# A change to a kernel

A Trainium2 kernel in raw Bass. Each change is traced through the code before it is run; then its result is given, and at the end why.

## The inputs

From the reference program:

~~~python
D_MODEL = 1024
BATCH = 1
SEQ = 256
DEPTH = 2
N_MIXERS = 4
EPS = 1e-6
Q_BLOCK = 128
CHUNK = 128
MLA_HEADS = 8
MLA_NOPE = 128
MLA_ROPE = 64
MLA_V = 128
MLA_Q_LORA = 384
MLA_KV_LORA = 256
ROPE_THETA = 10000.0
DIFF_HEADS = 8
DIFF_HD = D_MODEL // (2 * DIFF_HEADS)
MLSTM_HEADS = 8
MLSTM_QK = D_MODEL // 2 // MLSTM_HEADS
MLSTM_V = D_MODEL // MLSTM_HEADS
RET_HEADS = D_MODEL // 256
RET_QK = 256
RET_V = 2 * D_MODEL // RET_HEADS
FFN_HIDDEN = 2816
CONV_W = 3
DEPTH_2 = 1
ATT_HEADS = 8
ATT_HEAD_DIM = 128
ATT_WIDTH = ATT_HEADS * ATT_HEAD_DIM
MOBA_BLOCK = 256
MOBA_TOPK = 3
Q_CHUNK = 128
ROPE_THETA_2 = 500000.0
ROPE_DIM = ATT_HEAD_DIM // 4
GDN_HEADS = 8
GDN_KDIM = 128
GDN_VDIM = 128
GDN_KWIDTH = GDN_HEADS * GDN_KDIM
GDN_VWIDTH = GDN_HEADS * GDN_VDIM
CONV_WIDTH = 4
GDN_CHUNK = 64
NEG = -1e30
IN_COLS = int(sum(IN_SPLITS))
IN_OFFSETS = [int(o) for o in np.cumsum(IN_SPLITS)[:-1]]
_drawn_inputs = setup_inputs
def setup_inputs(seed=0):
    out = dict(first_inputs(seed))
    for name, value in second_inputs(seed + 1).items():
        if name != "x":
            out[name + "_2"] = value
    return out
def setup_inputs(seed=0):
    import zlib
    import numpy as np
    out = dict(_drawn_inputs(seed))
    spreads = {}
    factors = {'ffn_conv_b': 3.934, 'diff_subln_g': 4.383, 'gdn_norm_w_2': 3.041, 'post_norm_w_2': 2.798}
    for name, (base, spread) in spreads.items():
        noise = np.random.default_rng([zlib.crc32(name.encode()), seed]).standard_normal(out[name].shape)
        drawn = base * np.exp(spread * noise) if base else spread * noise
        out[name] = __import__('jax').numpy.asarray(drawn.astype(out[name].dtype))
    for name, factor in factors.items():
        out[name] = (out[name] * factor).astype(out[name].dtype)
    return out
~~~

## The kernel

This version passes the check below. Parts that the changes do not touch are left out, as marked.

~~~python
from contextlib import ExitStack
import math
import numpy as np
import concourse.bass as bass
from concourse import mybir
F32 = mybir.dt.float32
F32R = mybir.dt.float32r
ALU = mybir.AluOpType
ACT = mybir.ActivationFunctionType
AX = mybir.AxisListType
P = 128
TOK = 256
NT = TOK // P
D = 1024
KB = D // P
EPS = 1e-6
HEADS = 8
FFN = 2816
FFN_STEPS = FFN // (2 * P)
PAIRS = HEADS // 2
MLA_QL, MLA_KVL, MLA_ROPE, MLA_NOPE = 384, 256, 64, 128
MLA_QB, MLA_KVB = MLA_QL // P, MLA_KVL // P
MLA_SCALE = (MLA_NOPE + MLA_ROPE) ** -0.5
MLA_DOWN = MLA_QL + MLA_KVL + MLA_ROPE
DIFF_SCALE = 64 ** -0.5
LAM_INIT = 0.8 - 0.6 * math.exp(-0.3)
ATT_SCALE = P ** -0.5
# ... lines 28 to 30 left out
    def __init__(self, name, widths, count, gpsimd_low=(), lagging=()):
        self.name, self.widths, self.count, self.gpsimd_low, self.lagging = name, widths, count, gpsimd_low, lagging
        self.base = {}
def phases():
    every = {k: 1024 for k in range(6)}
    four = {k: 1024 for k in range(4)}
    ph = dict(
        down_a=Phase("down_a", {k: MLA_DOWN for k in range(6)}, 1),
        down_b=Phase("down_b", {k: MLA_DOWN for k in range(2)}, 1),
        mla=Phase("mla", {0: MLA_QB * 256, 1: MLA_KVB * 256, 2: 1024}, HEADS, lagging=(2,)),
        ffn0=Phase("ffn0", every, FFN_STEPS, (3,), (5,)),
        diff=Phase("diff", {k: 1024 for k in (2, 0, 1, 3)}, HEADS, (1, 3), (3,)),
        ffn1=Phase("ffn1", every, FFN_STEPS, (3,), (5,)),
# ... lines 44 to 49 left out
    used = dict.fromkeys(range(6), 0)
# ... lines 51 to 57 left out
    ph["att"].after, ph["out"].after = [ph["out"]], []
    return ph
# ... lines 60 to 67 stand in the diff
NVEC = sum(w for _, w in VEC.values())
FIRST_VEC = VEC["conv"][0]
# ... lines 70 to 72 left out
for _n, _w in (("ident", P), ("upper", P), ("strict_lower", P), ("level1", P), ("level1_t", P),
               ("levels", LEVELS * P), ("ones", P), ("causal", 3 * P), ("dist", NT * TOK),
               ("mla_cos", NT * MLA_ROPE), ("mla_sin", NT * MLA_ROPE), ("mla_rot", TOK),
               ("att_cos", NT * 2 * ROT), ("att_sin", NT * 2 * ROT)):
    _const(_n, _w)
NCONST = sum(w for _, w in CONST.values())
def constants():
    c = np.zeros((P, NCONST), np.float32)
    def put(name, a):
        o, w = CONST[name]
        c[:, o:o + w] = np.asarray(a, np.float32).reshape(P, w)
# ... lines 84 to 112 left out
def lay_out(a):
# ... lines 114 to 116 left out
    def put(name, x):
        o, w = VEC[name]
        v[:, o:o + w] = np.asarray(x).reshape(P, w)
# ... lines 120 to 127 stand in the diff
    put("gdn_gain", channels(f["gdn_norm_w_2"][0]))
    put("conv", f["conv_w_2"][0].reshape(4, 3, HEADS, P).transpose(3, 2, 1, 0))
    taps = np.concatenate([f["ffn_conv_w"], f["ffn_conv_b"][:, None]], 1)
    put("ffn_conv", taps.reshape(2, 4, 2, FFN_STEPS, 2, P).transpose(5, 0, 3, 4, 2, 1))
    slopes = 2.0 ** (-8.0 * np.arange(1, HEADS + 1) / HEADS)
    put("slope", np.broadcast_to(-slopes / DIFF_SCALE, (P, HEADS)))
    put("dt", np.broadcast_to(np.repeat(f["dt_bias_2"][0], 2), (P, 16)))
# ... lines 135 to 145 stand in the diff
    down = np.concatenate([f["mla_w_dq"][0], f["mla_w_dkv"][0]], 1).reshape(KB, P, MLA_DOWN)
    chunks("down_a", {k: down[k:k + 1] for k in range(6)})
    chunks("down_b", {k: down[6 + k:7 + k] for k in range(2)})
    def rows(w):
# ... lines 150 to 156 left out
    for layer in range(2):
        up = f["ffn_w_up"][layer].reshape(KB, P, 2, FFN_STEPS, 2, P)
# ... lines 159 to 178 left out
def build(nc, dram, y_out):
    ph = phases()
    ctx = ExitStack()
    scope = [ctx]
    def sb(name, shape, dt=F32):
        return scope[-1].enter_context(nc.sbuf_tensor(name, shape, dt))
# ... lines 185 to 188 left out
    def sem(name):
        return ctx.enter_context(nc.semaphore(name))
    def sems(prefix, names):
        return {n: sem(f"{prefix}_{n}") for n in names.split()}
    raw = [sb(f"raw{k}", [P, 1024]) for k in range(5)]
    high = [sb(f"high{k}", [P, 1024], F32R) for k in range(5)]
    low = [sb(f"low{k}", [P, 1024], F32R) for k in range(5)]
# ... lines 196 to 209 stand in the diff
    open_scope()
    raw.append(sb("raw5", [P, 1024]))
# ... lines 212 to 218 stand in the diff
    def vcol(name, at=0, width=None):
        o, w = VEC[name]
        if isinstance(at, int):
# ... lines 222 to 227 stand in the diff
        return ap.unsqueeze(1).to_broadcast([P, n, ap.shape[1]])
    landed = [sem(f"landed{k}") for k in range(6)]
    high_done = [sem(f"high_done{k}") for k in range(6)]
    low_done = [sem(f"low_done{k}") for k in range(6)]
    used = [sem(f"used{k}") for k in range(6)]
    def load(sp, p, k, i):
        n, w = p.base[k] + i, p.widths[k]
        src = dram[f"w_{p.name}_{k}"]
        if not (isinstance(n, int) and n == 0):
            sp.wait_ge(low_done[k], n)
        at = slice(i * P, (i + 1) * P) if isinstance(i, int) else bass.ds(i * P, P)
# ... lines 239 to 251 left out
    def refill(split, p, k, i):
        if not (isinstance(i, int) and i == p.count - 1):
            return split(p, k, i + 1)
        for q in p.after:
            if k in q.widths:
                return split(q, k, 0)
# ... lines 258 to 264 left out
    def lo_of(eng, is_gpsimd=False):
        return lambda p, k, i: split_low(eng, is_gpsimd, p, k, i)
    def chunk_ready(pe, p, k, i):
        pe.wait_ge(low_done[k], p.base[k] + i + 1)
    def mm3(pe, out, lhs, rhs, start, stop):
        pe.matmul(out, lhs[0], rhs[0], start=start, stop=False)
        pe.matmul(out, lhs[0], rhs[1], start=False, stop=False)
        return pe.matmul(out, lhs[1], rhs[0], start=False, stop=stop)
    def both(h, l, *at):
# ... lines 274 to 296 stand in the diff
        def __call__(self, ins):
            ins.then_inc(self.s, 1)
            self.k += 1
            assert self.k <= self.per
            self.eng.wait_ge(self.s, self.at + self.k)
    def over(eng, count, body, peel_end=1):
        body(0)
        with eng.Fori(1, count - peel_end) as i:
            body(eng.snap(i))
# ... lines 306 to 315 stand in the diff
                act.wait_ge(*turned(bank))
            if p >= banks:
                act.wait_ge(s["xl"], base + p - banks + 1)
            act.activation(h, src, ACT.Copy, scale=gain).then_inc(s["xh"], 1)
    def evac_split_dve(dve, items, base, s):
# ... lines 321 to 393 stand in the diff
        sp.dma_start(vec[:, 0:FIRST_VEC], dram["vec"][:, 0:FIRST_VEC]).then_inc(g["tables"], 16)
    def start_later_sp(sp):
# ... lines 396 to 401 stand in the diff
    ckh, ckl = sb("ckh", [P, MLA_KVB, TOK], F32R), sb("ckl", [P, MLA_KVB, TOK], F32R)
    rope_pad = sb("rope_pad", [P, NT, P])
# ... lines 404 to 409 left out
    oh, ol = sb("oh", [P, TOK], F32R), sb("ol", [P, TOK], F32R)
    def down_pe(pe):
        for b in range(KB):
# ... lines 413 to 419 stand in the diff
                last = mm3(pe, acc[:, 2 + t, 0:320], x, wslot(k, MLA_QL, MLA_DOWN), b == 0, b == KB - 1)
            last.then_inc(used[k], 1)
        pe.wait_ge(m["cn"], 4)
        pe.wait_ge(m["rope_k"], 3)
        for src, bank, half in ((0, 0, 0), (1, 0, 1), (2, 1, 0), (3, 1, 1), (4, 2, 0), (5, 2, 1)):
# ... lines 425 to 427 left out
            if half:
                last.then_inc(m["turned"], 1)
    latent = sb("latent", [P, NT, 5 * P])
    def latent_items():
        def item(src, bank, half):
            h, l, gain = ((cqh, cql, vcol("q_gain", src, 1)) if src < 3 else (ckh, ckl, vcol("kv_gain", src - 3, 1)))
# ... lines 434 to 436 left out
    def down_act(act):
        split = hi_of(act)
# ... lines 439 to 443 left out
        for t in range(NT):
            act.activation(hn[:, t, MLA_QL:MLA_QL + MLA_KVL], acc[:, 2 + t, 0:MLA_KVL], ACT.Square,
                           accum_out=stat[:, 6 + t:7 + t]).then_inc(m["sq"], 1)
# ... lines 447 to 459 left out
    def down_dve(dve):
        split = lo_of(dve)
# ... lines 462 to 464 left out
        dve.tensor_tensor(mean[:, 4:8], stat[:, 4:8], vcol("norm_scale", 0, 4), ALU.mult).then_inc(m["mean"], 1)
        dve.wait_ge(m["mean"], 1)
        dve.tensor_scalar(mean[:, 4:8], mean[:, 4:8], EPS, None, ALU.add).then_inc(m["mean"], 1)
# ... lines 468 to 472 left out
        dve.tensor_tensor(rope_pad[:, :, MLA_ROPE:P], rope_a[:], rope_b[:], ALU.add).then_inc(m["rope_k"], 1)
        dve.wait_ge(m["root"], 1)
        for t in range(NT):
            dve.tensor_scalar(latent[:, t, 0:MLA_QL], acc[:, t, 0:MLA_QL], stat[:, 12 + t:13 + t], None, ALU.mult).then_inc(m["cn"], 1)
            dve.tensor_scalar(latent[:, t, MLA_QL:5 * P], acc[:, 2 + t, 0:MLA_KVL], stat[:, 14 + t:15 + t], None,
                              ALU.mult).then_inc(m["cn"], 1)
        for k in range(2):
            refill(split, ph["down_b"], k, 0)
# ... lines 481 to 486 stand in the diff
        def queries_keys(j):
            chunk_ready(pe, ph["mla"], 0, j)
            chunk_ready(pe, ph["mla"], 1, j)
            if isinstance(j, int) and j == 0:
                pe.wait_ge(m["xl"], 5)
# ... lines 492 to 495 left out
            project_t(pe, W[0][:, TOK:2 * TOK], 1, 256, 0, (ckh, ckl), MLA_KVB).then_inc(m["qk"], 1)
# ... lines 497 to 541 left out
        with pe.Fori(2, HEADS - 1) as r:
            head(pe.snap(r))
# ... lines 544 to 550 stand in the diff
            act.wait_ge(m["qk"], j + 1)
            act.activation(q_sb[:], W[0][:, 0:TOK], ACT.Copy)
            act.activation(k_sb[:], W[0][:, TOK:2 * TOK], ACT.Copy).then_inc(h["qkev"], 1)
        def head(i):
# ... lines 555 to 557 left out
            for t in range(NT):
                last = act.activation(prob[:, t, :], W[2][:, t * TOK:(t + 1) * TOK], ACT.Exp, bias=soft[:, 4 + t:5 + t],
                                      scale=MLA_SCALE, accum_out=soft[:, 8 + t:9 + t])
# ... lines 561 to 577 left out
        split = lo_of(dve)
# ... lines 579 to 605 left out
            dve.tensor_tensor(ol[:], W[3][:, 0:TOK], oh[:], ALU.subtract).then_inc(h["ol"], 1)
# ... lines 607 to 614 left out
    hh = [sb(f"hh{j}", [P, TOK], F32R) for j in range(2)]
    hl = [sb(f"hl{j}", [P, TOK], F32R) for j in range(2)]
    def ffn_pe(pe, layer):
        p = (ph["ffn0"], ph["ffn1"])[layer]
        done = layer * FFN_STEPS
        def up(j, i):
            for gate, bank in ((1, 2 * j), (0, 2 * j + 1)):
                chunk_ready(pe, p, bank, i)
                if not (isinstance(i, int) and i + done == 0):
                    pe.wait_ge(f[j]["g_tap"] if gate else f[j]["v_tap"], 2 * (i + done))
                first = isinstance(i, int) and i == 0 and j == 0 and gate
                project_t(pe, W[bank][:, 0:TOK], bank, arriving=2 * layer + 1 if first else None).then_inc(used[bank], 1)
        def down(j, i, start=False, stop=False):
            chunk_ready(pe, p, 4 + j, i)
            pe.wait_ge(f[j]["hl"], i + done + 1)
            rows_out(pe, 4 + j, hh[j], hl[j], start, stop).then_inc(used[4 + j], 1)
        def step(i):
            up(0, i)
            if not (isinstance(i, int) and i == 0):
# ... lines 634 to 641 stand in the diff
    def ffn_act(act, layer):
        p = (ph["ffn0"], ph["ffn1"])[layer]
        done = layer * FFN_STEPS
        split = hi_of(act)
        def block(j, i, between):
            late = j == 1 and isinstance(i, int) and i == FFN_STEPS - 1
            for value in range(2):
                bank, s = 2 * j + value, f[j]
                act.wait_ge(used[bank], p.base[bank] + i + 1)
                if value and not (isinstance(i, int) and i + done == 0):
                    act.wait_ge(s["h32"], i + done)
                act.activation((cg, cv)[value][j][:], W[bank][:, 0:TOK], ACT.Identity,
                               scale=ffn_taps(layer, i, j, value, 1, 0),
                               bias=ffn_taps(layer, i, j, value, 3, 0)).then_inc((s["g_mid"], s["v_mid"])[value], 1)
                if not late:
                    refill(split, p, bank, i)
            act.wait_ge(f[j]["g_tap"], 2 * (i + done) + 2)
            act.activation(gelu[j][:], cg[j][:], ACT.Gelu_apprx_tanh).then_inc(f[j]["gelu"], 1)
            act.wait_ge(f[j]["h32"], i + done + 1)
            if not (isinstance(i, int) and i + done == 0):
                act.wait_ge(used[4 + j], used_before(i, j))
            act.activation(hh[j][:], h32[j][:], ACT.Copy).then_inc(f[j]["hh"], 1)
            if late:
                for bank in (2 * j, 2 * j + 1):
                    refill(split, p, bank, i)
            between()
        def used_before(i, j):
            return p.base[4 + j] + i
# ... lines 670 to 677 stand in the diff
        p = (ph["ffn0"], ph["ffn1"])[layer]
        done = layer * FFN_STEPS
        split = lo_of(dve)
        def block(j, i):
            last_step = isinstance(i, int) and i == FFN_STEPS - 1
            for value in range(2):
                bank, s = 2 * j + value, f[j]
                mid, tap, c = (s["g_mid"], s["v_mid"])[value], (s["g_tap"], s["v_tap"])[value], (cg, cv)[value][j]
                dve.wait_ge(mid, i + done + 1)
                dve.scalar_tensor_tensor(c[:, 1:TOK], W[bank][:, 0:TOK - 1], ffn_taps(layer, i, j, value, 0, 0),
                                         c[:, 1:TOK], ALU.mult, ALU.add).then_inc(tap, 1)
                dve.wait_ge(tap, 2 * (i + done) + 1)
                dve.scalar_tensor_tensor(c[:, 0:TOK - 1], W[bank][:, 1:TOK], ffn_taps(layer, i, j, value, 2, 0),
                                         c[:, 0:TOK - 1], ALU.mult, ALU.add).then_inc(tap, 1)
                if not (j and last_step):
                    refill(split, p, bank, i)
# ... lines 694 to 703 stand in the diff
            refill(split, p, 4, i)
        over(dve, FFN_STEPS, step)
        refill(split, p, 5, FFN_STEPS - 1)
    def ffn_pool(pool, layer):
        p = (ph["ffn0"], ph["ffn1"])[layer]
        done = layer * FFN_STEPS
        split = lo_of(pool, True)
        def hidden(j, i):
            s = f[j]
            pool.wait_ge(s["gelu"], i + done + 1)
            pool.wait_ge(s["v_tap"], 2 * (i + done) + 2)
# ... lines 715 to 718 left out
            pool.tensor_tensor(hl[j][:], h32[j][:], hh[j][:], ALU.subtract).then_inc(s["hl"], 1)
        def step(i):
            hidden(0, i)
            if not (isinstance(i, int) and i == 0):
                refill(split, p, 5, i - 1)
            refill(split, p, 0, i)
            refill(split, p, 1, i)
            hidden(1, i)
            refill(split, p, 2, i)
            refill(split, p, 3, i)
            refill(split, p, 4, i)
            if isinstance(i, int) and i == FFN_STEPS - 1:
                first_of_next(split, p)
# ... lines 732 to 743 left out
        dve.tensor_scalar(sub[:], vcol("sub_gain"), 1.0 - LAM_INIT, None, ALU.mult)
# ... lines 745 to 755 left out
    def diff_pe(pe):
# ... lines 757 to 760 left out
        def values(j):
# ... lines 762 to 764 left out
            project_t(pe, W[1][:, 0:TOK], 2).then_inc(used[2], 1)
# ... lines 766 to 770 left out
        def turn_result(i):
            pe.wait_ge(d["on"], i + 1)
            for t in range(NT):
                last = pe.transpose(W[3][:, t * P:(t + 1) * P], onorm[:, t, :], ident)
            last.then_inc(d["ot"], 1)
# ... lines 776 to 783 stand in the diff
            pe.wait_ge(h["qkev"], i + 1 + DIFF_SEEN)
# ... lines 785 to 827 left out
        split = hi_of(act)
# ... lines 829 to 876 left out
        split = lo_of(dve)
# ... lines 878 to 894 left out
            dve.scalar_tensor_tensor(ol[:], W[3][:, 0:TOK], sub[:], oh[:], ALU.mult, ALU.subtract).then_inc(h["ol"], 1)
# ... lines 896 to 942 left out
        split = lo_of(pool, True)
        def result_root(i):
            pool.wait_ge(d["ms"], i + 1)
            pool.tensor_tensor(stat[:, 12:14], mean[:, 4:6], power[:, 0:2], ALU.pow).then_inc(d["root"], 1)
# ... lines 947 to 964 left out
    z_ = sems("z", "pe act dve")
# ... lines 966 to 969 left out
    gdn_gain = sb("gdn_gain", [P, 1])
    obh, obl = sb("obh", [P, HEADS, TOK], F32R), sb("obl", [P, HEADS, TOK], F32R)
# ... lines 972 to 978 stand in the diff
                last = mm3(pe, W[0][:, t * 16:(t + 1) * 16], (xh[:, b, t * P:(t + 1) * P], xl[:, b, t * P:(t + 1) * P]),
                           wslot(4, b * 16, (b + 1) * 16), b == 0, b == KB - 1)
        last.then_inc(used[4], 1)
# ... lines 982 to 988 left out
    def gates_act(act):
        act.wait_ge(z_["dve"], 1)
        act.activation(gate["th"][:], W[0][:, 0:32].rearrange("p (t x) -> p x t", t=NT)[:, 0:8, :], ACT.Tanh,
                       scale=0.5).then_inc(z_["act"], 1)
# ... lines 993 to 1014 left out
        dve.scalar_tensor_tensor(gate["sp"][:], gate["z"][:], 0.0, gate["ln"][:], ALU.max, ALU.add).then_inc(z_["dve"], 1)
# ... lines 1016 to 1020 left out
        dve.tensor_scalar(gdn_gain[:], vcol("gdn_gain"), 0.5, None, ALU.mult).then_inc(z_["dve"], 1)
# ... lines 1022 to 1030 left out
    e_ = sems("e", "turned turned_v sums cums tv grown sq mean root tk back backev dd exp lu be kk mk mt mtev init_g bm init_v "
              "xm tt x t f1 f1ev f2 f2ev f3 f3ev f4 osq oss om oroot on ot o32 oh ol chain")
    tanh_ = [sb(f"tanh{x}", [P, TOK]) for x in range(4)]
    open_scope()
    conv = [sb(f"conv{x}", [P, TOK]) for x in range(3)]
# ... lines 1036 to 1039 left out
    mean8, root8, fac8 = sb("mean8", [P, 8]), sb("root8", [P, 8]), sb("fac8", [P, 8])
    sq = sb("sq", [P, 8, P])
# ... lines 1042 to 1177 left out
    def gate_at(name, j, step=1, chunk=None):
# ... lines 1179 to 1188 left out
        dve.tensor_scalar(mean8[:], ssq[:], 0.25, EPS, ALU.mult, ALU.add).then_inc(e_["mean"], 1)
# ... lines 1190 to 1221 left out
    def init_dve(dve, j):
        dve.wait_ge(e_["mtev"], j + 1)
        chain = Chain(dve, e_["init_v"], 2, j)
        chain(dve.tensor_tensor(bm[:, 1, :, :], mt[:], repeat(cst("level1_t"), 4), ALU.mult))
# ... lines 1226 to 1232 stand in the diff
            pool.wait_ge(e_["mk"], j)
        for e in range(2):
            pool.tensor_tensor(mask_e[:, e, 1, :, :], dec_u[:, 2 * e:2 * e + 2, :], repeat(cst("upper"), NT), ALU.mult)
        last = pool.tensor_tensor(dec_l[:], dec_l[:], repeat(cst("strict_lower"), 4), ALU.mult)
# ... lines 1237 to 1370 left out
        split = hi_of(act)
# ... lines 1372 to 1402 left out
        split = hi_of(act)
# ... lines 1404 to 1436 left out
        dve.tensor_tensor(ogn[:], quad(A[1]), spread(root4[:], P), ALU.mult).then_inc(e_["on"], 1)
# ... lines 1438 to 1462 left out
        split = lo_of(pool, True)
# ... lines 1464 to 1481 left out
        pool.tensor_tensor(obl[:, pair, :], og32[:], obh[:, pair, :], ALU.subtract).then_inc(e_["ol"], 1)
    def gdn_pool(pool):
        split = lo_of(pool, True)
# ... lines 1485 to 1574 left out
        split = hi_of(act)
# ... lines 1576 to 1625 left out
        split = lo_of(dve)
# ... lines 1627 to 1681 left out
    def att_pool(pool):
        split = lo_of(pool, True)
        def head(i):
# ... lines 1685 to 1691 left out
            at = slice(i, i + 1) if isinstance(i, int) else bass.ds(i, 1)
# ... lines 1693 to 1705 left out
    mgh, mgl = sb("mgh", [P, TOK], F32R), sb("mgl", [P, TOK], F32R)
    def out_pe(pe):
# ... lines 1708 to 1714 stand in the diff
                chunk_ready(pe, ph["out"], k, i)
                if not is0(i):
                    pe.wait_ge(freed[0], i + freed[1])
                project_t(pe, W[k][:, 0:TOK], k, x=x).then_inc(used[k], 1)
                if k == 1 and not is0(i):
                    add_output(i - 1, start=isinstance(i, int) and i == 1)
        pe.wait_ge(h["ol"], HEADS + ATT_SEEN)
        pe.wait_ge(t_["zs"], HEADS)
        pe.wait_ge(e_["ol"], PAIRS)
# ... lines 1724 to 1729 left out
        split = hi_of(act)
# ... lines 1731 to 1747 left out
        split = lo_of(dve)
# ... lines 1749 to 1766 left out
    def out_pool(pool):
        split = lo_of(pool, True)
        def group(i):
            refill(split, ph["out"], 0, i)
            refill(split, ph["out"], 1, i)
            if not is0(i):
                refill(split, ph["out"], 4, i - 1)
# ... lines 1774 to 1781 stand in the diff
        start_sp(sp)
# ... lines 1783 to 1792 left out
        def load_loop(p):
# ... lines 1794 to 1804 left out
            with sp.Fori(2, p.count) as r:
                i = sp.snap(r)
                order = [*prompt, *p.lagging] if late else [*prompt[:2], *p.lagging, *prompt[2:]]
# ... lines 1808 to 1829 left out
        for p in ph.values():
            if p.name == "gdn":
                load_pairs(p, ph["gdnz"])
# ... lines 1833 to 1841 stand in the diff
        pre_pe(pe, 0)
# ... lines 1843 to 1857 left out
    def _(act):
# ... lines 1859 to 1861 left out
        act.wait_ge(g["tables"], 32)
        pre_act_split(act, 0)
        for k in range(2, 6):
# ... lines 1865 to 1890 stand in the diff
        out_act(act)
# ... lines 1892 to 1928 stand in the diff
        out_dve(dve)
        post_dve(dve, 4, ph["out"], 4)
# ... lines 1931 to 1957 stand in the diff
    import concourse.bacc as bacc
# ... lines 1959 to 1961 left out
    dram = {n[3:]: nc.dram_tensor(n, a.shape, F32, kind="ExternalInput").ap() for n, a in arrays.items()}
# ... lines 1963 to 1966 left out
~~~

## The check

Each version is built for the chip and then run in the instruction-level simulator with its race detector on. The run must end, and the outputs must be finite and agree with the reference within bounds. A version can fail by a data race, a semaphore race, a deadlock, NaN or inf, wrong values, a read of memory that it has not written, or a refusal by the build. The simulator fills memory that was never written with NaN and refuses most reads of bytes that still belong to an earlier tile. The race detector takes semaphore waits and drains, with what follows from them, as order. Queue order serves between TensorE's matmuls and transposes, except in the row-tile case below; on another engine it does not order a compute instruction's write after an earlier compute instruction's read, whatever the distance. It also counts as data races, when nothing orders them, two engines on one PSUM bank and 32-partition quadrant, reads included; two matmuls from different row tiles of one tiling mode into one bank and quadrant; and two Pool instructions in which different Q7 cores both read or both write the same 16 partitions, the cores being counted from each operand's start partition. A wait on an engine's compute instruction covers its earlier compute instructions. Most reads of SBUF or PSUM bytes last written under another tensor's name are refused, padding included.

## Change 1, to the kernel above

~~~diff
--- before.py
+++ after.py
@@ -60,8 +60,8 @@
 VEC = {}
 def _vec(name, width):
     VEC[name] = (sum(w for _, w in VEC.values()), width)
-for _n, _w in (("pre_gain", 5 * KB), ("q_gain", MLA_QB), ("kv_gain", MLA_KVB), ("sub_gain", 1),
-               ("gdn_gain", 1), ("norm_scale", 8), ("conv", HEADS * 12), ("ffn_conv", 2 * FFN_STEPS * 16),
+for _n, _w in (("q_gain", MLA_QB), ("kv_gain", MLA_KVB), ("sub_gain", 1),
+               ("gdn_gain", 1), ("norm_scale", 8), ("power", 8), ("conv", HEADS * 12), ("ffn_conv", 2 * FFN_STEPS * 16),
                ("slope", HEADS), ("dt", 2 * HEADS), ("a_log", 2 * HEADS), ("lam", 256),
                ("l2_factor", 8)):
     _vec(_n, _w)
@@ -120,8 +120,6 @@
     def channels(x):
         return x.reshape(-1, P).T
     ng = f["norm_g"]
-    put("pre_gain", np.concatenate([channels(g) for g in (ng[0, 0], ng[0, 2], ng[1, 0], ng[1, 2],
-                                                          f["pre_norm_w_2"][0])], 1))
     put("q_gain", channels(f["mla_q_norm_g"][0]))
     put("kv_gain", channels(f["mla_kv_norm_g"][0]))
     put("sub_gain", channels(f["diff_subln_g"][0]))
@@ -135,11 +133,14 @@
     put("a_log", np.broadcast_to(np.repeat(f["a_log_2"][0], 2), (P, 16)))
     put("lam", np.broadcast_to(f["diff_lambda"][0].reshape(-1), (P, 256)))
     put("norm_scale", np.broadcast_to(np.array([1 / MLA_QL, 1 / MLA_QL, 1 / MLA_KVL, 1 / MLA_KVL, 0, 0, 0, 0]), (P, 8)))
+    put("power", np.full((P, 8), -0.5))
     fac = np.array([0.5 * P ** -0.5, 0.5 * P ** -0.5, 0.5, 0.5] * 2)
     put("l2_factor", np.broadcast_to(fac, (P, 8)))
     out["vec"] = v
-    out["post_gain"] = np.ascontiguousarray(np.broadcast_to(
-        np.stack([ng[0, 1], ng[0, 3], ng[1, 1], ng[1, 3], f["post_norm_w_2"][0]])[:, None], (5, P, D)))
+    post = np.stack([ng[0, 1], ng[0, 3], ng[1, 1], ng[1, 3], f["post_norm_w_2"][0]])
+    pre = np.stack([ng[0, 0], ng[0, 2], ng[1, 0], ng[1, 2], f["pre_norm_w_2"][0]])
+    out["post_gain"] = np.ascontiguousarray(np.broadcast_to(post[:, None], (5, P, D)))
+    out["pre_gain"] = np.ascontiguousarray(np.broadcast_to(pre[:, None], (5, P, D)))
     def chunks(name, parts):
         for slot, x in parts.items():
             out[f"w_{name}_{slot}"] = np.ascontiguousarray(x).reshape(x.shape[0] * P, -1)
@@ -196,14 +197,14 @@
     const = sb("const", [P, NCONST])
     vec = sb("vec", [P, NVEC])
     post_gain = sb("post_gain_sb", [P, D])
+    pre_gain = sb("pre_gain_sb", [P, D])
     hid = sb("hid", [P, NT, D])
     hn = sb("hn", [P, NT, D])
     junk = sb("junk", [P, 512])
     xh = sb("xh", [P, KB, TOK], F32R)
     xl = sb("xl", [P, KB, TOK], F32R)
-    stat = sb("stat", [P, 16])
+    stat = sb("stat", [P, 24])
     mean = sb("mean", [P, 16])
-    power = sb("power", [P, 8])
     v_sb = sb("v_sb", [P, NT, P])
     soft = sb("soft", [P, 16])
     o32 = sb("o32", [P, TOK])
@@ -212,7 +213,8 @@
     high.append(sb("high5", [P, 1024], F32R))
     low.append(sb("low5", [P, 1024], F32R))
     acc = ctx.enter_context(nc.psum_tensor("acc", [P, 4, 512], F32))
-    W = [ctx.enter_context(nc.psum_tensor(f"work{k}", [P, 512], F32)) for k in range(4)]
+    work = ctx.enter_context(nc.psum_tensor("work", [P, 4, 512], F32))
+    W = [work[:, k, :] for k in range(4)]
     def cst(name, shape=None, **dims):
         o, w = CONST[name]
         return const[:, o:o + w] if shape is None else const[:, o:o + w].rearrange(shape, **dims)
@@ -222,6 +224,7 @@
             return vec[:, o + at:o + at + (width or w)]
         return vec[:, bass.ds(at + o, width)]
     ident = cst("ident")
+    power = vcol("power")
     def spread(ap, n):
         return ap.unsqueeze(2).to_broadcast([P, ap.shape[1], n])
     def repeat(ap, n):
@@ -274,23 +277,27 @@
         return h[at], l[at]
     def wslot(k, a, b):
         return high[k][:, a:b], low[k][:, a:b]
-    SPLIT_ORDER = [0, 2, 4, 6, 1, 3, 5, 7]
     def project_t(pe, out, k, width=P, offset=0, x=None, blocks=KB, arriving=None):
         x = x or (xh, xl)
-        order = range(blocks) if arriving is None else SPLIT_ORDER
-        for n, b in enumerate(order):
-            if arriving is not None:
-                pe.wait_ge(n_["xl"], KB * arriving + max(n + 1, 5))
+        for b in range(blocks):
+            if arriving is not None and b % 4 == 0:
+                pe.wait_ge(n_["xl"], 4 * arriving + 2 + b // 2)
             o = b * width + offset
-            last = mm3(pe, out, wslot(k, o, o + P), (x[0][:, b, :], x[1][:, b, :]), n == 0, n == blocks - 1)
+            last = mm3(pe, out, wslot(k, o, o + P), (x[0][:, b, :], x[1][:, b, :]), b == 0, b == blocks - 1)
+        return last
+    def rows_of_tile(pe, t, k, oh, ol, start, stop):
+        for half in range(2):
+            c = half * 512
+            last = mm3(pe, acc[:, 2 * t + half, :], (oh[:, t * P:(t + 1) * P], ol[:, t * P:(t + 1) * P]),
+                       wslot(k, c, c + 512), start, stop)
         return last
     def rows_out(pe, k, oh, ol, start, stop):
         for t in range(NT):
-            for half in range(2):
-                c = half * 512
-                last = mm3(pe, acc[:, 2 * t + half, :], (oh[:, t * P:(t + 1) * P], ol[:, t * P:(t + 1) * P]),
-                           wslot(k, c, c + 512), start, stop)
+            last = rows_of_tile(pe, t, k, oh, ol, start, stop)
         return last
+    def rows_out_end(pe, k, oh, ol):
+        rows_of_tile(pe, 0, k, oh, ol, False, True).then_inc(q_["acc"], 1)
+        rows_of_tile(pe, 1, k, oh, ol, False, True).then_inc(used[k], 1)
     class Chain:
         def __init__(self, eng, s, per, i, seen=0):
             self.eng, self.s, self.per, self.at, self.k = eng, s, per, i * per + seen, 0
@@ -306,10 +313,10 @@
         for i in range(count - peel_end, count):
             body(i)
     g = sems("g", "x tables const")
-    n_ = sems("n", "hid sq mean root hn turned xh xl")
+    n_ = sems("n", "hid sq mean root hn turned xh xl gain")
     h = sems("h", "qkev s mx sm e p pt ptev vev pv oh ol rope roped turned turned_ev")
     DIFF_SEEN, ATT_SEEN = HEADS, 2 * HEADS
-    q_ = sems("q", "sq mean root upd gain")
+    q_ = sems("q", "acc sq mean root upd gain")
     def evac_split_act(act, items, banks, base, s, turned=None):
         for p, (src, gain, h, l, bank) in enumerate(items):
             if turned:
@@ -321,73 +328,128 @@
         for p, (src, gain, h, l, bank) in enumerate(items):
             dve.wait_ge(s["xh"], base + p + 1)
             dve.scalar_tensor_tensor(l, src, gain, h, ALU.mult, ALU.subtract).then_inc(s["xl"], 1)
-    def x_items(n):
-        out = []
-        for p in range(KB):
-            b = SPLIT_ORDER[p]
-            out.append((W[b // 2][:, (b % 2) * TOK:(b % 2 + 1) * TOK], vcol("pre_gain", n * KB + b, 1),
-                        xh[:, b, :], xl[:, b, :], b // 2))
-        return out
+    def turned(t, half):
+        return work[:, 2 * t + half, :].rearrange("p (b k) -> p b k", k=P)
+    def x_part(x, t, half):
+        return x[:, 4 * half:4 * half + 4, t * P:(t + 1) * P]
     def pre_pe(pe, n):
         for t in range(NT):
-            pe.wait_ge(n_["hn"], 2 * n + t + 1)
-            for b in range(KB):
-                last = pe.transpose(W[b // 2][:, (b % 2) * TOK + t * P:(b % 2) * TOK + (t + 1) * P],
-                                    hn[:, t, b * P:(b + 1) * P], ident)
-                if b % 2 and t == NT - 1:
-                    last.then_inc(n_["turned"], 1)
+            for half in range(2):
+                pe.wait_ge(n_["hn"], 4 * n + 2 * t + half + 1)
+                for b in range(4):
+                    at = (4 * half + b) * P
+                    last = pe.transpose(work[:, 2 * t + half, b * P:(b + 1) * P], hn[:, t, at:at + P], ident)
+                last.then_inc(n_["turned"], 1)
+    def cols(half):
+        return slice(512 * half, 512 * half + 512)
+    def pre_square(act, n, t):
+        for half in range(2):
+            if n:
+                act.wait_ge(n_["hid"], 4 * (n - 1) + 2 * t + half + 1)
+            elif half == 0:
+                act.wait_ge(g["x"], 16)
+            c = cols(half)
+            act.activation(hn[:, t, c], hid[:, t, c], ACT.Square, scale=1 / 32,
+                           accum_out=stat[:, 16 + 2 * t + half:17 + 2 * t + half]).then_inc(n_["sq"], 1)
+    def pre_split_act(act, n, t):
+        for half in range(2):
+            act.wait_ge(n_["turned"], 4 * n + 2 * t + half + 1)
+            act.activation(x_part(xh, t, half), turned(t, half), ACT.Copy).then_inc(n_["xh"], 1)
+    def pre_mean(dve, n, t):
+        dve.wait_ge(n_["sq"], 4 * n + 2 * t + 2)
+        dve.tensor_scalar(mean[:, t:t + 1], stat[:, 16 + 2 * t:17 + 2 * t], stat[:, 17 + 2 * t:18 + 2 * t], EPS,
+                          ALU.add, ALU.add).then_inc(n_["mean"], 1)
+    def pre_norm(dve, n, t, half):
+        dve.wait_ge(n_["root"], 2 * n + t + 1)
+        if t == 0 and half == 0:
+            dve.wait_ge(n_["gain"], 16 * (n + 1))
+        c = cols(half)
+        dve.scalar_tensor_tensor(hn[:, t, c], hid[:, t, c], stat[:, 8 + t:9 + t], pre_gain[:, c], ALU.mult,
+                                 ALU.mult).then_inc(n_["hn"], 1)
+    def pre_split_dve(dve, n):
+        for half in range(2):
+            for t in range(NT):
+                dve.wait_ge(n_["xh"], 4 * n + 2 * t + half + 1)
+                dve.tensor_tensor(x_part(xl, t, half), turned(t, half), x_part(xh, t, half),
+                                  ALU.subtract).then_inc(n_["xl"], 1)
+    def pre_pool(pool, n, t):
+        pool.wait_ge(n_["mean"], 2 * n + t + 1)
+        pool.tensor_tensor(stat[:, 8 + t:9 + t], mean[:, t:t + 1], power[:, 0:1], ALU.pow).then_inc(n_["root"], 1)
+    def acc_ready(eng, n, t, p, k):
+        if t == 0:
+            eng.wait_ge(q_["acc"], n + 1)
+        else:
+            eng.wait_ge(used[k], p.base[k] + p.count)
+    def post_square(act, n, t, p, k):
+        acc_ready(act, n, t, p, k)
+        for half in (0, 1):
+            if half == 1:
+                act.wait_ge(q_["upd"], 4 * n + 2 * t + 1)
+            at = 4 * t + 2 * half
+            act.activation(xh[:, at:at + 2, :].rearrange("p b k -> p (b k)"), acc[:, 2 * t + half, :], ACT.Square, scale=1 / 32,
+                           accum_out=stat[:, 20 + 2 * t + half:21 + 2 * t + half]).then_inc(q_["sq"], 1)
+    def post_gained(dve, n, t, p, k):
+        acc_ready(dve, n, t, p, k)
+        if t == 0:
+            dve.wait_ge(q_["gain"], 16 * (n + 1))
+        for half in (1, 0):
+            if half == 0:
+                dve.wait_ge(q_["sq"], 4 * n + 2 * t + 1)
+            dve.tensor_tensor(hn[:, t, cols(half)], acc[:, 2 * t + half, :], post_gain[:, cols(half)],
+                              ALU.mult).then_inc(q_["upd"], 1)
+    def post_mean(dve, n, t):
+        dve.wait_ge(q_["sq"], 4 * n + 2 * t + 2)
+        dve.tensor_scalar(mean[:, 2 + t:3 + t], stat[:, 20 + 2 * t:21 + 2 * t], stat[:, 21 + 2 * t:22 + 2 * t], EPS,
+                          ALU.add, ALU.add).then_inc(q_["mean"], 1)
+    def post_add(dve, n, t):
+        dve.wait_ge(q_["upd"], 4 * n + 2 * t + 2)
+        dve.wait_ge(q_["root"], 2 * n + t + 1)
+        for half in range(2):
+            c = cols(half)
+            dve.scalar_tensor_tensor(hid[:, t, c], hn[:, t, c], stat[:, 10 + t:11 + t], hid[:, t, c], ALU.mult,
+                                     ALU.add).then_inc(n_["hid"], 1)
+    def post_pool(pool, n, t):
+        pool.wait_ge(q_["mean"], 2 * n + t + 1)
+        pool.tensor_tensor(stat[:, 10 + t:11 + t], mean[:, 2 + t:3 + t], power[:, 0:1], ALU.pow).then_inc(q_["root"], 1)
+    def post_act(act, n, p, k):
+        for t in range(NT):
+            post_square(act, n, t, p, k)
+    def post_dve(dve, n, p, k):
+        for t in range(NT):
+            post_gained(dve, n, t, p, k)
+            post_mean(dve, n, t)
+            post_add(dve, n, t)
     def pre_act(act, n):
         for t in range(NT):
-            if n:
-                act.wait_ge(n_["hid"], 2 * (n - 1) + t + 1)
-            elif t == 0:
-                act.wait_ge(g["x"], 16)
-            act.activation(hn[:, t, :], hid[:, t, :], ACT.Square, accum_out=stat[:, t:t + 1]).then_inc(n_["sq"], 1)
+            pre_square(act, n, t)
     def pre_act_split(act, n):
-        evac_split_act(act, x_items(n), 4, KB * n, n_, lambda bank: (n_["turned"], 4 * n + bank + 1))
+        for t in range(NT):
+            pre_split_act(act, n, t)
     def pre_dve(dve, n):
+        pre_mean(dve, n, 0)
+        pre_norm(dve, n, 0, 0)
+        pre_mean(dve, n, 1)
+        pre_norm(dve, n, 0, 1)
+        for half in range(2):
+            pre_norm(dve, n, 1, half)
+    def boundary_act(act, n, p, k):
+        post_act(act, n, p, k)
+        pre_act(act, n + 1)
+        pre_act_split(act, n + 1)
+    def boundary_dve(dve, n, p, k):
+        post_dve(dve, n, p, k)
+        pre_dve(dve, n + 1)
+        pre_split_dve(dve, n + 1)
+    def boundary_pool(pool, n):
         for t in range(NT):
-            dve.wait_ge(n_["sq"], 2 * n + t + 1)
-            dve.tensor_scalar(mean[:, t:t + 1], stat[:, t:t + 1], 1.0 / D, EPS, ALU.mult, ALU.add).then_inc(n_["mean"], 1)
-            dve.wait_ge(n_["root"], 2 * n + t + 1)
-            dve.tensor_scalar(hn[:, t, :], hid[:, t, :], stat[:, 8 + t:9 + t], None, ALU.mult).then_inc(n_["hn"], 1)
-    def pre_dve_split(dve, n):
-        evac_split_dve(dve, x_items(n), KB * n, n_)
-    def pre_pool(pool, n):
+            post_pool(pool, n, t)
         for t in range(NT):
-            pool.wait_ge(n_["mean"], 2 * n + t + 1)
-            pool.tensor_tensor(stat[:, 8 + t:9 + t], mean[:, t:t + 1], power[:, 0:1], ALU.pow).then_inc(n_["root"], 1)
-    def post_act(act, n, p, k):
-        act.wait_ge(used[k], p.base[k] + p.count)
-        for t in range(NT):
-            if t:
-                act.wait_ge(q_["upd"], 2 * n + 1)
-            act.activation(xh[:, 4 * t:4 * t + 4, :].rearrange("p b k -> p (b k)"),
-                           acc[:, 2 * t:2 * t + 2, :].rearrange("p a b -> p (a b)"), ACT.Square,
-                           accum_out=stat[:, 2 + t:3 + t]).then_inc(q_["sq"], 1)
-    def post_dve(dve, n, p, k):
-        dve.wait_ge(q_["gain"], 16 * (n + 1))
-        dve.wait_ge(used[k], p.base[k] + p.count)
-        for t in (1, 0):
-            if t == 0:
-                dve.wait_ge(q_["sq"], 2 * n + 1)
-                dve.tensor_scalar(mean[:, 2:3], stat[:, 2:3], 1.0 / D, EPS, ALU.mult, ALU.add).then_inc(q_["mean"], 1)
-            dve.tensor_tensor(hn[:, t, :], acc[:, 2 * t:2 * t + 2, :].rearrange("p a b -> p (a b)"), post_gain[:],
-                              ALU.mult).then_inc(q_["upd"], 1)
-        dve.wait_ge(q_["sq"], 2 * n + 2)
-        dve.tensor_scalar(mean[:, 3:4], stat[:, 3:4], 1.0 / D, EPS, ALU.mult, ALU.add).then_inc(q_["mean"], 1)
-        dve.wait_ge(q_["upd"], 2 * n + 2)
-        for t in range(NT):
-            dve.wait_ge(q_["root"], 2 * n + t + 1)
-            dve.scalar_tensor_tensor(hid[:, t, :], hn[:, t, :], stat[:, 10 + t:11 + t], hid[:, t, :], ALU.mult,
-                                     ALU.add).then_inc(n_["hid"], 1)
-    def post_pool(pool, n):
-        for t in range(NT):
-            pool.wait_ge(q_["mean"], 2 * n + t + 1)
-            pool.tensor_tensor(stat[:, 10 + t:11 + t], mean[:, 2 + t:3 + t], power[:, 0:1], ALU.pow).then_inc(q_["root"], 1)
-        if n < 4:
-            pool.wait_ge(q_["upd"], 2 * n + 2)
-            pool.dma_start(post_gain[:], dram["post_gain"][n + 1]).then_inc(q_["gain"], 16)
+            pre_pool(pool, n + 1, t)
+        pool.wait_ge(q_["upd"], 4 * n + 4)
+        pool.dma_start(post_gain[:], dram["post_gain"][n + 1]).then_inc(q_["gain"], 16)
+        if n < 3:
+            pool.wait_ge(n_["hn"], 4 * n + 8)
+            pool.dma_start(pre_gain[:], dram["pre_gain"][n + 2]).then_inc(n_["gain"], 16)
     def start_sp(sp):
         sp.dma_start(hid[:], dram["x"].rearrange("(t p) d -> p t d", p=P)).then_inc(g["x"], 16)
         sp.dma_start(const[:, 0:P], dram["const"][:, 0:P]).then_inc(g["tables"], 16)
@@ -396,6 +458,7 @@
         sp.dma_start(const[:, P:NCONST], dram["const"][:, P:NCONST]).then_inc(g["const"], 16)
         sp.dma_start(vec[:, FIRST_VEC:NVEC], dram["vec"][:, FIRST_VEC:NVEC]).then_inc(g["const"], 16)
     def start_pool(pool):
+        pool.dma_start(pre_gain[:], dram["pre_gain"][0]).then_inc(n_["gain"], 16)
         pool.dma_start(post_gain[:], dram["post_gain"][0]).then_inc(q_["gain"], 16)
     m = sems("m", "sq mean root cn turned xh xl krev rope_k qk")
     cqh, cql = sb("cqh", [P, MLA_QB, TOK], F32R), sb("cql", [P, MLA_QB, TOK], F32R)
@@ -413,7 +476,7 @@
             p, k = (ph["down_a"], b) if b < 6 else (ph["down_b"], b - 6)
             chunk_ready(pe, p, k, 0)
             if b == 0:
-                pe.wait_ge(n_["xl"], KB)
+                pe.wait_ge(n_["xl"], 4)
             for t in range(NT):
                 x = (xh[:, b, t * P:(t + 1) * P], xl[:, b, t * P:(t + 1) * P])
                 mm3(pe, acc[:, t, 0:MLA_QL], x, wslot(k, 0, MLA_QL), b == 0, b == KB - 1)
@@ -481,6 +544,8 @@
         evac_split_dve(dve, latent_items(), 0, m)
         first_of_next(split, ph["down_b"])
     def down_pool(pool):
+        pool.wait_ge(n_["hn"], 4)
+        pool.dma_start(pre_gain[:], dram["pre_gain"][1]).then_inc(n_["gain"], 16)
         pool.wait_ge(m["mean"], 2)
         pool.tensor_tensor(stat[:, 12:16], mean[:, 4:8], power[:, 0:4], ALU.pow).then_inc(m["root"], 1)
     def mla_pe(pe):
@@ -544,7 +609,7 @@
         head(HEADS - 1)
         chunk_ready(pe, ph["mla"], 2, HEADS - 1)
         pe.wait_ge(h["ol"], HEADS)
-        rows_out(pe, 2, oh, ol, False, True).then_inc(used[2], 1)
+        rows_out_end(pe, 2, oh, ol)
     def mla_act(act):
         split = hi_of(act)
         def take_qk(j):
@@ -634,8 +699,23 @@
                 down(1, i - 1)
             up(1, i)
             down(0, i, start=isinstance(i, int) and i == 0)
-        over(pe, FFN_STEPS, step)
-        down(1, FFN_STEPS - 1, stop=True)
+        step(0)
+        with pe.Fori(1, FFN_STEPS - 1) as r:
+            step(pe.snap(r))
+        last = FFN_STEPS - 1
+        up(0, last)
+        up(1, last)
+        down(1, last - 1)
+        for t in range(NT):
+            for j in range(2):
+                if t == 0:
+                    chunk_ready(pe, p, 4 + j, last)
+                    pe.wait_ge(f[j]["hl"], last + done + 1)
+                rows = rows_of_tile(pe, t, 4 + j, hh[j], hl[j], False, j == 1)
+                if t == 0 and j == 1:
+                    rows.then_inc(q_["acc"], 1)
+                if t == 1:
+                    rows.then_inc(used[4 + j], 1)
     def ffn_taps(layer, i, j, value, tap, lo_, hi_=None):
         at = layer * FFN_STEPS * 16 + (2 * j + value) * 4 + tap
         return vcol("ffn_conv", i * 16 + at, 1)
@@ -670,8 +750,11 @@
         def step(i):
             if isinstance(i, int) and i == FFN_STEPS - 1:
                 first_of_next(split, p)
-            block(0, i, lambda: None if isinstance(i, int) and i == 0 else refill(split, p, 5, i - 1))
-            block(1, i, lambda: refill(split, p, 4, i))
+            end = isinstance(i, int) and i == FFN_STEPS - 1
+            block(0, i, lambda: None if end or isinstance(i, int) and i == 0 else refill(split, p, 5, i - 1))
+            block(1, i, lambda: refill(split, p, 5, i - 1) if end else refill(split, p, 4, i))
+            if end:
+                refill(split, p, 4, i)
         over(act, FFN_STEPS, step)
         refill(split, p, 5, FFN_STEPS - 1)
     def ffn_dve(dve, layer):
@@ -694,10 +777,11 @@
         def step(i):
             last_step = isinstance(i, int) and i == FFN_STEPS - 1
             block(0, i)
-            if not (isinstance(i, int) and i == 0):
+            if not last_step and not (isinstance(i, int) and i == 0):
                 refill(split, p, 5, i - 1)
             block(1, i)
             if last_step:
+                refill(split, p, 5, i - 1)
                 for bank in (2, 3):
                     refill(split, p, bank, i)
                 first_of_next(split, p)
@@ -776,8 +860,10 @@
         def add_output(i):
             chunk_ready(pe, ph["diff"], 3, i)
             pe.wait_ge(h["ol"], i + 1 + DIFF_SEEN)
-            int_ = isinstance(i, int)
-            rows_out(pe, 3, oh, ol, int_ and i == 0, int_ and i == HEADS - 1).then_inc(used[3], 1)
+            if isinstance(i, int) and i == HEADS - 1:
+                rows_out_end(pe, 3, oh, ol)
+            else:
+                rows_out(pe, 3, oh, ol, isinstance(i, int) and i == 0, False).then_inc(used[3], 1)
         def head(i):
             first = isinstance(i, int) and i == 0
             more = not (isinstance(i, int) and i == HEADS - 1)
@@ -972,7 +1058,7 @@
     def flat(t):
         return t[:].rearrange("p h t -> p (h t)")
     def gates_pe(pe):
-        pe.wait_ge(n_["xl"], KB * 5)
+        pe.wait_ge(n_["xl"], 4 * 5)
         chunk_ready(pe, ph["gates"], 4, 0)
         for t in range(NT):
             for b in range(KB):
@@ -1226,7 +1312,7 @@
         chain(dve.tensor_tensor(inv[:, 1, :, :], repeat(ident, 4), bm[:, 1, :, :], ALU.subtract))
     def root_pool(pool, j):
         pool.wait_ge(e_["mean"], j + 1)
-        pool.tensor_tensor(root8[:], mean8[:], power[:], ALU.pow).then_inc(e_["root"], 1)
+        pool.tensor_tensor(root8[:], mean8[:], power, ALU.pow).then_inc(e_["root"], 1)
     def mask_pool(pool, j):
         pool.wait_ge(e_["exp"], j + 1)
         if not is0(j):
@@ -1708,7 +1794,10 @@
         def add_output(i, start=False, stop=False):
             chunk_ready(pe, ph["out"], 4, i)
             pe.wait_ge(r_["ml"], i + 1 + DVE_SEEN)
-            rows_out(pe, 4, mgh, mgl, start, stop).then_inc(used[4], 1)
+            if stop:
+                rows_out_end(pe, 4, mgh, mgl)
+            else:
+                rows_out(pe, 4, mgh, mgl, start, stop).then_inc(used[4], 1)
         def group(i):
             for k, x, freed in ((0, (xh, xl), (r_["tha"], ACT_SEEN)), (1, (xh, xl), (r_["thb"], ACT_SEEN)),
                                 (2, (oah, oal), (r_["ma"], DVE_SEEN)), (3, (obh, obl), (r_["mb"], DVE_SEEN))):
@@ -1774,8 +1863,6 @@
             refill(split, ph["out"], 2, i)
             refill(split, ph["out"], 3, i)
         over(pool, HEADS, group)
-    stored = sem("stored")
-    ready = sems("s", "power")
     block = ctx.enter_context(nc.Block())
     @block.sync
     def _(sp):
@@ -1833,9 +1920,10 @@
             elif p.name != "gdnz":
                 load_loop(p)
         for t in range(NT):
-            sp.wait_ge(n_["hid"], 8 + t + 1)
-            sp.dma_start(y_out[t * P:(t + 1) * P, :], hid[:, t, :]).then_inc(stored, 16)
-        sp.wait_ge(stored, 16 * NT)
+            for half in range(2):
+                sp.wait_ge(n_["hid"], 16 + 2 * t + half + 1)
+                sp.dma_start(y_out[t * P:(t + 1) * P, cols(half)], hid[:, t, cols(half)]).then_inc(g["x"], 16)
+        sp.wait_ge(g["x"], 16 + 16 * NT * 2)
     @block.tensor
     def _(pe):
         pe.wait_ge(g["tables"], 32)
@@ -1865,26 +1953,18 @@
             split_high(act, ph["down_a"], k, 0)
         down_act(act)
         mla_act(act)
-        post_act(act, 0, ph["mla"], 2)
-        pre_act(act, 1)
-        pre_act_split(act, 1)
+        boundary_act(act, 0, ph["mla"], 2)
         first_of_next(hi_of(act), ph["mla"])
         refill(hi_of(act), ph["mla"], 2, HEADS - 1)
         act.wait_ge(g["const"], 32)
         ffn_act(act, 0)
-        post_act(act, 1, ph["ffn0"], 5)
-        pre_act(act, 2)
-        pre_act_split(act, 2)
+        boundary_act(act, 1, ph["ffn0"], 5)
         diff_setup_act(act)
         diff_act(act)
-        post_act(act, 2, ph["diff"], 3)
-        pre_act(act, 3)
-        pre_act_split(act, 3)
+        boundary_act(act, 2, ph["diff"], 3)
         refill(hi_of(act), ph["diff"], 3, HEADS - 1)
         ffn_act(act, 1)
-        post_act(act, 3, ph["ffn1"], 5)
-        pre_act(act, 4)
-        pre_act_split(act, 4)
+        boundary_act(act, 3, ph["ffn1"], 5)
         gates_act(act)
         gdn_act(act)
         att_act(act)
@@ -1892,37 +1972,28 @@
         post_act(act, 4, ph["out"], 4)
     @block.vector
     def _(dve):
-        dve.memset(power[:], -0.5).then_inc(ready["power"], 1)
         dve.wait_ge(g["x"], 16)
         pre_dve(dve, 0)
         for k in range(2):
             split_low(dve, False, ph["down_a"], k, 0)
         dve.wait_ge(g["tables"], 32)
-        pre_dve_split(dve, 0)
+        pre_split_dve(dve, 0)
         for k in range(2, 6):
             split_low(dve, False, ph["down_a"], k, 0)
         dve.wait_ge(g["const"], 32)
         down_dve(dve)
         mla_dve(dve)
-        post_dve(dve, 0, ph["mla"], 2)
-        pre_dve(dve, 1)
-        pre_dve_split(dve, 1)
+        boundary_dve(dve, 0, ph["mla"], 2)
         first_of_next(lo_of(dve), ph["mla"])
         refill(lo_of(dve), ph["mla"], 2, HEADS - 1)
         ffn_dve(dve, 0)
-        post_dve(dve, 1, ph["ffn0"], 5)
-        pre_dve(dve, 2)
-        pre_dve_split(dve, 2)
+        boundary_dve(dve, 1, ph["ffn0"], 5)
         diff_setup_dve(dve)
         diff_dve(dve)
-        post_dve(dve, 2, ph["diff"], 3)
-        pre_dve(dve, 3)
-        pre_dve_split(dve, 3)
+        boundary_dve(dve, 2, ph["diff"], 3)
         refill(lo_of(dve), ph["diff"], 3, HEADS - 1)
         ffn_dve(dve, 1)
-        post_dve(dve, 3, ph["ffn1"], 5)
-        pre_dve(dve, 4)
-        pre_dve_split(dve, 4)
+        boundary_dve(dve, 3, ph["ffn1"], 5)
         gates_dve(dve)
         gdn_dve(dve)
         att_dve(dve)
@@ -1931,27 +2002,25 @@
     @block.gpsimd
     def _(pool):
         start_pool(pool)
-        pool.wait_ge(ready["power"], 1)
-        pre_pool(pool, 0)
+        pool.wait_ge(g["tables"], 32)
+        for t in range(NT):
+            pre_pool(pool, 0, t)
         down_pool(pool)
-        post_pool(pool, 0)
-        pre_pool(pool, 1)
+        boundary_pool(pool, 0)
         first_of_next(lo_of(pool, True), ph["mla"])
         ffn_pool(pool, 0)
-        post_pool(pool, 1)
-        pre_pool(pool, 2)
+        boundary_pool(pool, 1)
         diff_pool(pool)
-        post_pool(pool, 2)
-        pre_pool(pool, 3)
+        boundary_pool(pool, 2)
         refill(lo_of(pool, True), ph["diff"], 3, HEADS - 1)
         ffn_pool(pool, 1)
-        post_pool(pool, 3)
-        pre_pool(pool, 4)
+        boundary_pool(pool, 3)
         pool.wait_ge(g["const"], 32)
         gdn_pool(pool)
         att_pool(pool)
         out_pool(pool)
-        post_pool(pool, 4)
+        for t in range(NT):
+            post_pool(pool, 4, t)
     close_scope()
     ctx.close()
 def kernel(**inputs):
~~~

### Trace

1. Hunks in order.
 - VEC: `pre_gain` (40 columns) leaves, `power` (8) enters ahead of `conv`.
 - `lay_out`: `power` filled with -0.5; DRAM `pre_gain` [5, P, D] added.
 - SBUF: `pre_gain_sb` added, `stat` grows to 24 columns, the `power` tensor goes.
 - PSUM: four `work{k}` become one `work` [P, 4, 512].
 - `project_t` loses SPLIT_ORDER; `rows_of_tile` and `rows_out_end` arrive; semaphores `n_["gain"]` and `q_["acc"]` added.
 - Pre and post norms are rewritten by tile and half: counts of 4 per n on `hn`, `turned`, `xh`, `xl`, `n_["sq"]`, `q_["sq"]`, `upd`, `hid`.
 - `down_pe` and `gates_pe` wait counts change; `down_pool` issues a gain DMA.
 - Last step of the FFN is reordered on PE, ACT and DVE.
 - mla, diff and out end with `rows_out_end`.
 - `stored` and `ready` are removed; the stores use `g["x"]`; engine blocks call `boundary_*`.

2. Tables. Before `conv` the columns are 3+2+1+1+8+8 = 23, so `power` is columns 15 to 22, inside `vec[:, 0:FIRST_VEC]`. That load and the `ident` load each add 16 to `g["tables"]`. Pool now executes `pool.wait_ge(g["tables"], 32)` before its first pow, in place of the removed `ready["power"]` wait. `power[:, 0:4]` and the whole [P, 8] in `root_pool` are inside the view. Closed.

3. Space and semaphores. Added 4096 + 32 B, removed 32 columns of `vec` (128 B) and `power` (32 B): 3968 B net per partition. The total cannot be formed, since many allocations are left out. Two semaphores in, two out (`stored`, `s_power`). PSUM stays at eight banks: `acc` four, `work` four. `W[k]` is now a view; every printed use slices it.

4. Gain DMAs. `start_pool` brings `n_["gain"]` to 16. `down_pool` waits hn 4 (all four reads for n=0), then 32. `boundary_pool(0)` waits hn 8, then 48; n=1: hn 12, 64; n=2: hn 16, 80. `pre_norm` waits 16(n+1), so n=4 needs 80: met. Could Pool wait for hn that needs a later DMA? hn 8 needs gain 32, issued in `down_pool`. No. `post_gain` reloads after `upd` 4n+4, which covers all four reads; its values 16 to 80 match.

5. Post norm, n=0. PE runs tile 0 into acc banks 0, 1 and increments `acc` to 1, then tile 1 into banks 2, 3, incrementing `used[2]`. For t=0 ACT squares bank 0 (sq=1) while DVE multiplies bank 1 (upd=1). ACT then takes bank 1 after upd≥1, DVE bank 0 after sq≥1. For t=1 the same on banks 2 and 3 with upd≥3, sq≥3, after `used[k]` reaches base+count. Do two engines ever share a bank? PE has left 0 and 1 by `acc`; ACT and DVE swap under waits. No.
 - ACT's scratch goes to xh blocks 0–3 then 4–7. PE's reads of xh precede the tile-0 rows, and the `acc` wait covers them; in the FFN `up(1, last)` precedes the rows.
 - `post_mean` waits sq 4n+2t+2 and reads columns 20+2t and 21+2t, fp32 both. Scale 1/32 squared is 1/1024, so the sum is the mean. `post_add` waits upd 4n+2t+2 (a same-engine read after write, which the Trainium skill's Vector engine page says needs a wait) and root.

6. Pre norm. `pre_square` for n+1 waits `hid` 4n+2t+half+1, so it overwrites `hn[:, t, c]` after `post_add` read it. `pre_mean` waits both halves; `pre_norm` waits root, which follows from those squares and hence from `hid`, so DVE's read of its own `hid` is ordered. On n=0 the first square waits `g["x"]`; later ACT instructions follow that wait. The last trip, n=4, needs sq 20 and hid 16: increments exist.

7. Transposes. PE waits hn 4n+2t+half+1 and fills bank 2t+half with four blocks of 128 columns, 512 in all. Are earlier work-bank readers finished? hn comes from DVE, and through root and mean from ACT's squares, so both engines' earlier PSUM reads are covered.
 - ACT evacuates banks 0,1,2,3 giving xh 1 to 4. DVE visits (t0,h0),(t1,h0),(t0,h1),(t1,h1), waiting xh 1,3,2,4. Each bank is read by DVE only after ACT. Input shapes [P,4,128] match; one PSUM tensor input per DVE instruction.

8. `project_t` with arriving=1: b=0 waits xl 4+2+0=6, b=4 waits 4+2+2=8. At 6 both tiles of half 0 are in xl, blocks 0–3. Is the written bank free? The FFN's first projection has gate=1, bank=0; bank 0 was read last at xl=5. Bank 1 comes after the wait for 8. Closed. The first diff projection is left out; any use of `arriving` there is not visible. The old scheme freed, at xl 5 within the group, only work bank 0 completely, and the new one frees bank 0 by 2. `down_pe` waits 4 and `gates_pe` 20, the totals for n=0 and n=4.

9. FFN last step. PE: up(0,10), up(1,10), down(1,9), then tile 0 for j=0,1, tile 1 for j=0,1. Chunk 10 of slot 5 needs ACT's `refill(split, p, 5, 9)`, now in block 1's `between`. Does a cycle form?
 - ACT block(1,10) waits `used[5]` at base+10, given by down(1,9), which needs only step 9's hl and up(1,10). Up(1,10) needs chunks split in step 9. Then ACT writes hh[1] and Pool makes hl[1].
 - ACT next refills 2 and 3 (freed by up(1,10)), then slot 5, then slot 4 last. Slot 4's refill waits `used[4]`, incremented at tile 1 after tile 0's j=1, which needs slot 5's chunk: split earlier. DVE also puts slot 5 after block 1 and before 2, 3 and 4.
 - Pool still calls `refill(5, 9)` before `hidden(1, 10)`. If Pool really split slot 5 it would wait for ACT's high part, which waits for h32 from `hidden(1)`: a hang. `Phase("ffn0", every, FFN_STEPS, (3,), (5,))` names only slot 3 for gpsimd, and DVE refills slot 5 itself, so the Pool call is read as idle; the filter's body is left out.

10. One residue of step 9: ACT now needs the next phase's slots 2 and 3 landed before splitting slot 5's chunk 10. SP would block if it loaded a following slot-5 chunk first. For ffn0 the next phase, diff, has no slot 5. After ffn1 the order of gates, gdn and gdnz is left out, so that stays open but unsupported.
 - PE accumulation: `start` False, `stop` at j==1, in queue order into acc banks 2t and 2t+1. `used[5]` comes last of all, matching `acc_ready` with k=5.

11. Stores. `hid` 17 to 20 gates four [128, 512] pieces, the half order matching `post_add`. `g["x"]` goes from 16 to 80 and only the sum is awaited. Can a store's increment meet the early wait for 16? Stores follow hid 17, which depends on ACT and DVE having passed those waits. No; and the total 80 needs all 16 parts of every DMA.

12. Weighing. No printed line shows a fault. The riskiest new access is PE writing work bank 0 while xl is half done; `pe.wait_ge(n_["xl"], 4 * arriving + 2 + b // 2)` closes it. Remaining doubt: the load order after ffn1, the unseen SBUF total and the unseen uses of `W`. The forecast is a pass.

Verdict before the run: it passes the check (chance of passing: 80 in 100).

### Result

The version passed the check. It also gave the right result on a Trainium2 chip.

## Why change 1 passed

A near version failed with a semaphore race:

~~~text
SemaphoreRace: Activation (I-4234) waits for semaphore $124 g_x >= 16, which can be met by SP (I-52) (incremented it to 16) and also by SP (I-53) (incremented it to 32): on hardware the wait may pass after either.
~~~

From that version to this one:

~~~diff
--- before.py
+++ after.py
@@ -348,5 +348,5 @@
                 act.wait_ge(n_["hid"], 4 * (n - 1) + 2 * t + half + 1)
             elif half == 0:
-                act.wait_ge(g["x"], 16 * (t + 1))
+                act.wait_ge(g["x"], 16)
             c = cols(half)
             act.activation(hn[:, t, c], hid[:, t, c], ACT.Square, scale=1 / 32,
@@ -386,5 +386,6 @@
             if half == 1:
                 act.wait_ge(q_["upd"], 4 * n + 2 * t + 1)
-            act.activation(junk[:], acc[:, 2 * t + half, :], ACT.Square, scale=1 / 32,
+            at = 4 * t + 2 * half
+            act.activation(xh[:, at:at + 2, :].rearrange("p b k -> p (b k)"), acc[:, 2 * t + half, :], ACT.Square, scale=1 / 32,
                            accum_out=stat[:, 20 + 2 * t + half:21 + 2 * t + half]).then_inc(q_["sq"], 1)
     def post_gained(dve, n, t, p, k):
@@ -451,6 +452,5 @@
             pool.dma_start(pre_gain[:], dram["pre_gain"][n + 2]).then_inc(n_["gain"], 16)
     def start_sp(sp):
-        for t in range(NT):
-            sp.dma_start(hid[:, t, :], dram["x"][t * P:(t + 1) * P, :]).then_inc(g["x"], 16)
+        sp.dma_start(hid[:], dram["x"].rearrange("(t p) d -> p t d", p=P)).then_inc(g["x"], 16)
         sp.dma_start(const[:, 0:P], dram["const"][:, 0:P]).then_inc(g["tables"], 16)
         sp.dma_start(vec[:, 0:FIRST_VEC], dram["vec"][:, 0:FIRST_VEC]).then_inc(g["tables"], 16)
@@ -545,4 +545,6 @@
         first_of_next(split, ph["down_b"])
     def down_pool(pool):
+        pool.wait_ge(n_["hn"], 4)
+        pool.dma_start(pre_gain[:], dram["pre_gain"][1]).then_inc(n_["gain"], 16)
         pool.wait_ge(m["mean"], 2)
         pool.tensor_tensor(stat[:, 12:16], mean[:, 4:8], power[:, 0:4], ALU.pow).then_inc(m["root"], 1)
@@ -1922,5 +1924,5 @@
                 sp.wait_ge(n_["hid"], 16 + 2 * t + half + 1)
                 sp.dma_start(y_out[t * P:(t + 1) * P, cols(half)], hid[:, t, cols(half)]).then_inc(g["x"], 16)
-        sp.wait_ge(g["x"], 16 * NT + 16 * NT * 2)
+        sp.wait_ge(g["x"], 16 + 16 * NT * 2)
     @block.tensor
     def _(pe):
@@ -1971,5 +1973,5 @@
     @block.vector
     def _(dve):
-        dve.wait_ge(g["x"], 32)
+        dve.wait_ge(g["x"], 16)
         pre_dve(dve, 0)
         for k in range(2):
~~~

The `g["x"]` semaphore is where it could most easily have broken. It serves the input load and, new here, the four output stores, while ACT and DVE wait on it at 16.

One load fills all of `hid`: `sp.dma_start(hid[:], ...).then_inc(g["x"], 16)`. So 16 can only mean that the whole input has landed. The stores wait on `n_["hid"]` 17 to 20, which follow from ACT and DVE work behind those waits, so no store can supply that 16. The end waits for 16 + 16·2·2 = 80, the sum of every increment.

The near version split the load by tile, with no wait between the two DMAs, and ACT waited for `16 * (t + 1)`. The message names two SP increments, I-52 (to 16) and I-53 (to 32), either of which can meet ACT's wait for 16. These are the two loads: the only other increments of `g["x"]` are the four stores, which come behind that wait. Tile 0's square could then start before tile 0 had landed. The deciding rule is in the message. The Trainium skill's DMA page gives the mechanism: engines finish independently, and a second DMA's early completions fill the first one's count. The changed lines restore one load and waits of 16.

The same diff redirects the square scratch and adds a `pre_gain` reload; the message ties neither to the race.

The trace in hindsight. Step 11 decided it: it asks whether another increment can meet the wait for 16, and recounts 16 to 80.

A false step, 9: down(1,9) "needs only step 9's hl and up(1,10)". It also calls `chunk_ready(pe, p, 4 + j, i)` for slot 5, chunk 9; ACT and DVE call `refill(split, p, 5, i - 1)` for that chunk in step i = 9, before the last step, so no cycle follows.

Step 9's idle Pool refill and its slot waits rest on left-out lines, as does step 10's load order. The pass settles that neither hangs in the simulator, that the SBUF total fits, and that unseen uses of `W` and `arriving` are accepted. The result also reports a right run on a chip.

To carry over. When a change splits a DMA or puts further DMAs on a semaphore already awaited, list every increment that can reach each awaited value. A wait below the total of the DMAs that can be in flight together does not show that a particular one has landed.
